# A change to a kernel

A Trainium2 kernel in raw Bass. Each change is traced through the code before it is run; then its result is given, and at the end why.

## The inputs

From the reference program:

~~~python
D_MODEL = 1024
BATCH = 1
SEQ = 1024
DEPTH = 1
N_MIXERS = 2
N_HGRN_LAYERS = (DEPTH + N_MIXERS - 1) // N_MIXERS
N_ATTN_LAYERS = (DEPTH - 1 + N_MIXERS - 1) // N_MIXERS
HGRN_HEAD_DIM = 128
HGRN_HEADS = D_MODEL // HGRN_HEAD_DIM
HGRN_CHUNK = 64
ATTN_HEADS = 16
ATTN_HEAD_DIM = D_MODEL // ATTN_HEADS
DILATED_GROUPS = ((128, 1), (512, 4), (2048, 16))
N_GROUPS = len(DILATED_GROUPS)
ATTN_BLOCK = 128
MLP_HIDDEN = 4 * D_MODEL
NORM_EPS = 1e-6
MIX_WIDTH = D_MODEL
CONV_WIDTH = MIX_WIDTH // 2
CONV_GROUPS = 8
CONV_K = 3
RET_WIDTH = MIX_WIDTH - CONV_WIDTH
RET_HEADS = 4
RET_HEAD_DIM = RET_WIDTH // RET_HEADS
RET_CHUNK = 128
ROPE_BASE = 10000.0
D_FF = 4 * D_MODEL
IN_COLS = 3 * CONV_WIDTH + 4 * RET_WIDTH
_drawn_inputs = setup_inputs
def setup_inputs(seed=0):
    out = dict(first_inputs(seed))
    for name, value in second_inputs(seed + 1).items():
        if name != "x":
            out[name + "_2"] = value
    return out
def setup_inputs(seed=0):
    import zlib
    import numpy as np
    out = dict(_drawn_inputs(seed))
    spreads = {}
    factors = {'hgrn_out_norm': 3.254, 'ret_norm_g_2': 3.215, 'norm_mlp': 2.721, 'conv_norm_g_2': 2.883}
    for name, (base, spread) in spreads.items():
        noise = np.random.default_rng([zlib.crc32(name.encode()), seed]).standard_normal(out[name].shape)
        drawn = base * np.exp(spread * noise) if base else spread * noise
        out[name] = __import__('jax').numpy.asarray(drawn.astype(out[name].dtype))
    for name, factor in factors.items():
        out[name] = (out[name] * factor).astype(out[name].dtype)
    return out
~~~

## The kernel

This version passes the check below. Parts that the changes do not touch are left out, as marked.

~~~python
from contextlib import ExitStack
import numpy as np
import concourse.bass as bass
from concourse import mybir
ALU = mybir.AluOpType
ACT = mybir.ActivationFunctionType
F32 = mybir.dt.float32
F32R = mybir.dt.float32r
U8 = mybir.dt.uint8
P = 128
D = 1024
S = 1024
KT = D // P
HALF = 512
NH = S // HALF
BLK = 128
NB = S // BLK
# ... lines 18 to 23 left out
HEADS1 = D // P
HEADS2 = 4
CONV_TILES = 4
# ... lines 27 to 36 left out
X_WINO = 4
B12 = 7
SWAPPED = (T2, T3, T4)
# ... lines 40 to 63 left out
T_NORM4 = T_NORM3 + 2
# ... lines 65 to 73 left out
        first = T_HGRN if n == 1 else T_HGRN2 + len(HG_ORDER) * (n - 2)
# ... lines 75 to 90 left out
    n, stride, first = step
# ... lines 92 to 97 left out
    n, stride, first = step
# ... lines 99 to 101 left out
def build(nc, stream, x_t, gains, conv_w, lower_bound, head_rows, head_scalars, rope, ident_in, ones_in, masks_in, x_park, op_park, out_t):
    with ExitStack() as ctx:
        cursor = [(nc.sbuf_base + 2047) // 2048 * 2048]
        def place(name, shape, dtype=F32, at=None):
            size = int(np.prod(shape[1:])) * (1 if dtype == U8 else 4)
# ... lines 107 to 114 left out
        def sem(name):
            return ctx.enter_context(nc.semaphore(name))
        KB = 1024
        at_x, at_r0, at_r1 = room(32 * KB), room(88 * KB), room(64 * KB)
        x_res = place("x_res", [P, KT, S], at=at_x)
# ... lines 120 to 130 left out
        sq_sum = place("sq_sum", [P, NH, HALF], at=at_sum)
# ... lines 132 to 134 left out
        work = place("work", [P, 4, HALF], at=at_work)
# ... lines 136 to 141 left out
        ident = place("ident", [P, P])
        ones = place("ones", [P, 3])
        gain = place("gain", [P, 9, KT])
        lb = place("lb", [P, 5, KT])
        cw = place("cw", [P, 3, CONV_TILES])
        tok_rms = place("tok_rms", [P, 2, NB, 2])
        G_MIX1, G_MLP1, G_MIX2, G_MLP2, G_FINAL, G_OUT1, G_OUT2, G_END1, G_END1_MIX2 = range(9)
# ... lines 149 to 153 left out
        def h_part(b, query, half=None):
# ... lines 155 to 190 left out
        for op, m, half in ((B11, 4, 0), (T1, 4, 1), (B21, 6, 0), (B22, 6, 1)):
# ... lines 192 to 223 left out
        prod_ps = ctx.enter_context(nc.psum_tensor("prod_ps", [P, 4, HALF], F32))
        side_ps = ctx.enter_context(nc.psum_tensor("side_ps", [P, 2, S], F32))
# ... lines 226 to 237 left out
        evac = sem("evac")
        side_done = sem("side_done")
# ... lines 240 to 244 left out
        x_landed = [[sem(f"x{half}_landed{k}") for k in range(KT)] for half in range(NH)]
# ... lines 246 to 249 left out
        x_parked = [sem(f"x_parked{n}") for n in range(len(SWAPPED))]
        x_back = [sem(f"x_back{n}") for n in range(len(SWAPPED))]
        op_parked = sem("op_parked")
        op_back = [sem(f"op_back{n}") for n in range(len(SWAPPED))]
# ... lines 254 to 274 left out
        sq_ready = sem("sq_ready")
        norm_sum = sem("norm_sum")
        var_ready = sem("var_ready")
        root_ready = sem("root_ready")
# ... lines 279 to 286 left out
        rms_widened = sem("rms_widened")
        states_ready = sem("states_ready")
        o_kept = sem("o_kept")
        o_normed = sem("o_normed")
        o_squared = sem("o_squared")
        v_t_ready = sem("v_t_ready")
# ... lines 293 to 298 stand in the diff
        banks = [prod_ps[:, n] for n in range(4)] + [side_ps[:, 0, 0:HALF], side_ps[:, 0, HALF:S]]
        inv_ps = side_ps[:, 1]
        near_banks = [banks[n] for n in (0, 1, 2, 3)]
        far_banks = [banks[n] for n in (4, 1, 5, 3)]
        bank_a, bank_b, bank_c = [banks[4], banks[2]], banks[5], banks[3]
        near_h = [stage[:, n] for n in range(4)]
        far_h = [op_raw[B21 + n // 2][:, n % 2] for n in range(4)]
        def plain_h(m):
            return [plain_raw[:, m + n % 2, (n // 2) * HALF:(n // 2 + 1) * HALF] for n in range(4)]
        Y_ORDER = SWAPPED + (T1,)
        PLAIN_ORDER = [piece for m in range(0, KT, 2) for piece in ((m, 0), (m + 1, 1), (m, 1), (m + 1, 0))]
        H_ORDER = (B11, T1, T2, B21, B22, T3, T4)
        def square_home(m, half):
            if m < X_WINO:
                return x_sq[:, half]
            if m < KT - 1:
                return x_raw[:, m + 1, half * HALF:(half + 1) * HALF]
            return stage[:, 0] if half else last_sq[:]
        early_product = side_ps[:, 0, HALF:S]
# ... lines 318 to 325 stand in the diff
            def load_unit(u, slot):
                sp.dma_start(w_raw[:, slot], stream[bass.ds(u, 1)].rearrange("u p k m -> (u p) k m")
                             ).then_inc(w_landed[slot], 16)
            def load_units(first, end):
                with sp.Fori(first // 2, end // 2) as i:
                    for slot in range(2):
                        sp.wait_ge(w_split, i * 2 + (slot - 1))
                        load_unit(i * 2 + slot, slot)
            def load_first(u, part):
                ks = slice(part * KT // 4, (part + 1) * KT // 4)
                sp.dma_start(w_raw[:, u, ks], stream[u, :, ks]).then_inc(first_landed[u][part], 16)
            def load_x(half, k):
                tok = slice(half * HALF, (half + 1) * HALF)
                sp.dma_start(x_in[:, k, tok], x_t[k, :, tok]).then_inc(x_landed[half][k], 16)
# ... lines 340 to 347 left out
            sp.dma_start(ones[:], ones_in).then_inc(tables_in, 16)
            sp.dma_start(ident[:], ident_in).then_inc(tables_in, 16)
            sp.dma_start(masks_f32[:], masks_in).then_inc(tables_in, 16)
            load_units(2, U_OUT1)
            sp.wait_ge(side_done, hgrn_step(HEADS1 + 1, "back") + 1)
            def load_next(u, slot):
                sp.wait_ge(w_split, u - 1)
# ... lines 355 to 357 left out
            def park_x(n):
                sp.dma_start(x_park[n], two(n)).then_inc(x_parked[n], 16)
            def fetch_x(n):
                sp.dma_start(two(n), x_park[n]).then_inc(x_back[n], 16)
            def mlp(u_before, u0, index):
                first_group, first_up = index * GROUPS[0], index * UP_PAIRS
                def park_new(n):
                    sp.wait_ge(evac, 2 * (u_before + 2 * n + 2))
                    park_x(n)
                def fetch_behind(g, r, u, n):
                    if n < 2:
                        sp.wait_ge(up_prod, at(g, 14, 7 * (first_up + r) + (3, 5)[n]))
                    else:
                        sp.wait_ge(prod, at(g, 16, 2 * (u0 + u) + 4))
                    fetch_x(n)
                def swap(g, n):
                    sp.wait_ge(down_taken, at(g, PAIR_PRODUCTS, first_group * PAIR_PRODUCTS + pair_index(n, "P4")))
                    park_x(n)
                def fetch_op(g, n):
                    sp.wait_ge(x_parked[n], at(g, 16, 16 * (index * PARKS[0] + 2)))
                    sp.dma_start(swapped[n][:].bitcast(F32), op_park[n].rearrange("p a (k t) -> p a k t", k=2)).then_inc(op_back[n], 16)
# ... lines 379 to 404 left out
                sp.wait_ge(y_ready, 4 * index + 4)
                for n in range(len(SWAPPED)):
                    sp.dma_start(op_park[n].rearrange("p a (k t) -> p a k t", k=2), swapped[n][:].bitcast(F32)).then_inc(op_parked, 16)
                sp.wait_ge(op_parked, 16 * len(SWAPPED) * (index + 1))
                groups, down = GROUPS[index], PLAIN_DOWN[index]
                with sp.Fori(0, groups - 1) as g:
# ... lines 411 to 414 left out
                for n in range(len(SWAPPED)):
# ... lines 416 to 418 left out
                        fetch_behind(groups, 3, 6, n)
            for k in range(KT):
                u = U_OUT1 + k
                sp.wait_ge(w_split, u - 1)
                load_unit(u, u % 2)
                sp.dma_start(x_res[:, k], x_t[k]).then_inc(x_again[k], 16)
# ... lines 425 to 436 stand in the diff
                pool.wait_ge(w_landed[slot], (u - slot) * 8 + 16)
                if slot_free is not None:
                    pool.wait_ge(*slot_free)
                elif not (isinstance(u, int) and u < 2):
                    pool.wait_ge(prod, u * 2 - 2)
# ... lines 442 to 444 left out
                for part in range(4):
                    ks = slice(part * KT // 4, (part + 1) * KT // 4)
                    low = nc.gpsimd.tensor_tensor(w_lo[:, slot, ks], w_raw[:, slot, ks],
                                                  w_hi[:, slot, ks].bitcast(F32), ALU.subtract)
                low.then_inc(w_split, 1)
            def split_after_late_start(u, slot, seen):
                pool.wait_ge(w_landed[slot], (u - slot) * 8 + 16)
                pool.wait_ge(tiles_used, seen)
                early, last = slice(0, KT - 1), slice(KT - 1, KT)
# ... lines 454 to 458 left out
                nc.gpsimd.tensor_copy(w_hi[:, slot, last], w_raw[:, slot, last]).then_inc(high_made, 1)
                pool.drain()
                nc.gpsimd.tensor_tensor(w_lo[:, slot, last], w_raw[:, slot, last],
                                        w_hi[:, slot, last].bitcast(F32), ALU.subtract).then_inc(w_split, 1)
            def split_third():
# ... lines 464 to 468 left out
                for part in range(4):
                    ks = slice(part * KT // 4, (part + 1) * KT // 4)
# ... lines 471 to 507 left out
            def split_both(u, q, s2_ahead=False):
# ... lines 509 to 516 left out
                for n in range(2):
                    for slot in range(2):
                        ks = slice(4 + 2 * n, 6 + 2 * n)
# ... lines 520 to 554 left out
            for u in range(2):
                for part in range(4):
                    ks = slice(part * KT // 4, (part + 1) * KT // 4)
                    pool.wait_ge(first_landed[u][part], 16)
                    high = nc.gpsimd.tensor_copy(w_hi[:, u, ks], w_raw[:, u, ks])
# ... lines 560 to 565 left out
                    low = nc.gpsimd.tensor_tensor(w_lo[:, u, ks], w_raw[:, u, ks], w_hi[:, u, ks].bitcast(F32),
# ... lines 567 to 571 left out
            split_after_late_start(U_OUT1 + 2, 0, 1)
            split_after_late_start(U_OUT1 + 3, 1, 2)
            split_units(U_OUT1 + 4, U_MLP1)
            split_mlp(U_MLP1, 0)
            split_units(U_MLP1 + PLAIN_DOWN[0] + 2, U_OUT2 + 2)
            split_after_late_start(U_OUT2 + 2, 0, 3)
# ... lines 578 to 583 stand in the diff
                if half == 0:
                    pe.wait_ge(w_split, u + 1)
                if not (isinstance(u, int) and u < 2):
                    pe.wait_ge(evac, u * 2 + (half - 3))
            def tiles(slot, half, region, ks, count=None, into=None):
                into = prod_ps[:, 2 * slot + half] if into is None else into
                act = slice(half * HALF, (half + 1) * HALF)
                for k in ks:
                    if count is not None:
                        pe.wait_ge(*count(k, half))
                    w_h, w_l = w_hi[:, slot, k], w_lo[:, slot, k]
                    a_h, a_l = hi[region][:, k, act], lo[region][:, k, act]
                    nc.tensor.matmul(into, w_h, a_h, start=(k == 0), stop=False)
                    nc.tensor.matmul(into, w_h, a_l, start=False, stop=False)
                    last = nc.tensor.matmul(into, w_l, a_h, start=False, stop=(k == KT - 1))
                return last
            def product(u, slot, half, region, count=None, mid=None):
                begin(u, slot, half)
                tiles(slot, half, region, range(KT // 2), count)
                if mid is not None:
                    mid()
                tiles(slot, half, region, range(KT // 2, KT), count).then_inc(prod, 1)
            def by_tile_then_half(ready, before):
                return lambda k, half: (ready, before + (2 * k + half + 1))
            def late_start(u, region, count, after):
                for b in range(4):
                    begin(u + b // 2, b // 2, b % 2)
                    last = tiles(b // 2, b % 2, region, range(KT - 1), count)
                    if b % 2:
                        last.then_inc(tiles_used, 1)
                    for step in after[b]:
                        step()
                for b in range(4):
                    tiles(b // 2, b % 2, region, [KT - 1], count).then_inc(prod, 1)
# ... lines 618 to 622 left out
            def pair_free(step):
                if not (isinstance(step, int) and step < 2):
                    pe.wait_ge(side_taken[step_pair(step)], earlier_uses(step))
                return step_pair(step)
            def taken_from(step):
                pe.wait_ge(side_taken[step_pair(step)], earlier_uses(step, 2))
            def all_taken(step):
# ... lines 630 to 632 left out
            def blocks_128(pair, lhs, rhs, n=NB):
                for c in range(n):
                    mm = nc.tensor.matmul(side_ps[:, pair, c * BLK:(c + 1) * BLK], lhs(c), rhs(c),
                                          start=True, stop=True)
                mm.then_inc(side_done, 1)
            def turn(pair, src):
                for c in range(NB):
                    mm = nc.tensor.transpose(side_ps[:, pair, c * BLK:(c + 1) * BLK], src(c), ident[:])
                mm.then_inc(side_done, 1)
            def block_of(x):
                return lambda c: x[:, c * BLK:(c + 1) * BLK]
            def outputs(pair, v, scores, state, q):
                for c in range(NB):
                    dst = side_ps[:, pair, c * BLK:(c + 1) * BLK]
                    mm = nc.tensor.matmul(dst, scores[:, c], v[:, c], start=True, stop=(c == 0))
                    if c > 0:
                        mm = nc.tensor.matmul(dst, q(c), state[:, c],
                                              start=False, stop=True)
                mm.then_inc(side_done, 1)
            def sums(pair, squares, groups=slice(0, 1), chunks=range(NB), finished=True):
                n = groups.stop - groups.start
                for c in chunks:
                    mm = nc.tensor.matmul(side_ps[:, pair, c * n:(c + 1) * n], squares[:, c * BLK:(c + 1) * BLK],
                                          ones[:, groups], start=True, stop=True)
                if finished:
                    mm.then_inc(side_done, 1)
            def spread(pair, which=0, wide=None, chunks=range(NB)):
                for c in chunks:
                    src = tok_rms[:, which, c, 0:1].to_broadcast([P, P]) if wide is None else wide[:, c]
                    mm = nc.tensor.transpose(side_ps[:, pair, c * BLK:(c + 1) * BLK], src, ident[:])
                mm.then_inc(side_done, 1)
            flat_sum = sq_sum[:].rearrange("p h t -> p (h t)")
            flat_sum_g = sq_sum_g[:].rearrange("p h t -> p (h t)")
            def norm_sums(t, count, total=flat_sum, chunks=range(NB)):
                all_taken(t)
                pe.wait_ge(norm_sum, count)
# ... lines 669 to 680 left out
            def hgrn_iteration(n, par, mid_start=False, i=None):
# ... lines 682 to 686 left out
                def level(number, h, b):
# ... lines 688 to 694 left out
                    size = (1 << number) // 2
                    for j in range(NB // 2):
# ... lines 697 to 699 left out
                        mm = nc.tensor.matmul(side_ps[:, pair, j * BLK:(j + 1) * BLK], h_mix[:, j], moving,
# ... lines 701 to 752 left out
            def tiles_as_split(u, count):
                for k in range(KT):
# ... lines 755 to 758 left out
                    last = tiles(u, 0, 0, [k], count)
# ... lines 760 to 762 left out
            tiles(0, 1, 0, range(KT), x_count).then_inc(prod, 1)
            tiles(1, 1, 0, range(KT)).then_inc(prod, 2)
# ... lines 765 to 770 left out
            tiles(0, 0, 0, range(KT - 2, KT), into=early_product).then_inc(prod, 1)
# ... lines 772 to 790 left out
            def wino(into, slot, which, operand, first):
                for kk in range(2):
                    w_h, w_l = weight(slot, which, kk)
                    a_h, a_l = operand[0][:, kk], operand[1][:, kk]
                    nc.tensor.matmul(into, w_h, a_h, start=first and kk == 0, stop=False, skip_group_check=not first)
                    nc.tensor.matmul(into, w_h, a_l, start=False, stop=False, skip_group_check=not first)
                    mm = nc.tensor.matmul(into, w_l, a_h, start=False, stop=kk == 1, skip_group_check=not first)
                return mm
# ... lines 799 to 823 stand in the diff
                        nc.tensor.matmul(into, w_h, a_h, start=k == 0, stop=False)
# ... lines 825 to 838 stand in the diff
                for n in (0, 2, 3):
                    piece(n, (0, 1), h_count)
                pe.wait_ge(evac, 2 * u - 2)
                piece(1, (0, 1), h_count)
                for n in range(4):
# ... lines 844 to 858 stand in the diff
                    pe.wait_ge(w_parts, at(g, 4 * GROUP_PAIRS, 4 * (first_pair + q) + part))
                def free(g, p, name):
                    pe.wait_ge(down_taken, at(g, PAIR_PRODUCTS, first_group * PAIR_PRODUCTS + pair_index(p, name)))
                def ready(g, op):
                    pe.wait_ge(s_ready, at(g, 7, 7 * first_group + H_ORDER.index(op) + 1))
                def first(g, p):
                    parts(g, 5 + p, 1)
                    if p == 0:
                        ready(g, B11)
                        pe.wait_ge(evac, at(g, 16, 2 * (u0 + 4)))
# ... lines 869 to 871 left out
                def fourth(g, p):
                    u = u0 + 6 + p
                    pe.wait_ge(w_split, at(g, 8, u + 1))
                    pe.wait_ge(evac, at(g, 16, 2 * u + 2))
# ... lines 876 to 910 left out
                def upper(into, i, half, first, start, mid=None):
                    act = slice(half * HALF, (half + 1) * HALF)
                    for kk in range(KT - X_WINO):
# ... lines 914 to 923 left out
                        mm = nc.tensor.matmul(into, w_l, a_h, start=False, stop=kk == KT - X_WINO - 1,
                                              skip_group_check=not first)
# ... lines 926 to 928 left out
                def first_up_pair(u, into, after_p3, after_p7):
# ... lines 930 to 932 left out
                    pe.wait_ge(evac, 2 * u - 2)
# ... lines 934 to 936 left out
                    pe.wait_ge(evac, 2 * u - 1)
# ... lines 938 to 957 left out
                def up_pair(g, r, q, u, into, both_split=True, new=False, behind_down=False, fetched=False, in_last=None):
# ... lines 959 to 989 left out
                    bank = b_u
                    both(S2, T2, False, 3, y_wait=1).then_inc(up_prod, 1)
                    bank = b_w
                    both(A12, B21, True, None).then_inc(up_prod, 1)
                    copied(g, r, 3)
                    bank = b_u
                    both(S3, T3, False, 4, y_wait=2).then_inc(up_prod, 1)
                    copied(g, r, 2)
                    bank = b_v
# ... lines 999 to 1068 left out
            def ret_iteration(n, par, first=False):
# ... lines 1070 to 1073 left out
                count = by_tile_then_half(u_ready, 48) if first else None
# ... lines 1075 to 1128 left out
            roots = HEADS1 + HEADS2 + CONV_TILES + 3
            mlp(U_MLP2, 1, 80, 2 * KT, T_NORM3, 5, roots + 1)
        @block.vector
        def _(dve):
            def tokens(half):
                return slice(half * HALF, (half + 1) * HALF)
            def bank(slot, half):
                return prod_ps[:, 2 * slot + half]
            def wait_prod(u, half):
                dve.wait_ge(prod, u * 2 + (half + 1))
            def done_step(step):
                dve.wait_ge(side_done, step_number(step) + 1)
                return side_ps[:, step_pair(step)]
            def taken(step):
                return side_taken[step_pair(step)]
            def factor(t, chunks=slice(0, NB)):
                nc.vector.tensor_scalar(one_norm[:, chunks], done_step(t)[:, chunks], 1.0 / D, EPS,
                                        ALU.mult, ALU.add).then_inc(taken(t), 1)
                dve.drain()
                nc.vector.reciprocal(one_norm[:, chunks], one_norm[:, chunks]).then_inc(var_ready, 1)
# ... lines 1149 to 1159 left out
            def add_squares(half, slot, total, count):
                dve.wait_ge(sq_ready, count)
                return nc.vector.tensor_tensor(total[:, half], total[:, half], work[:, slot], ALU.add)
# ... lines 1163 to 1431 left out
            def advance_to_mlp(u0, index, gain_row, high_before, sq_before, t_norm, reload=False):
# ... lines 1433 to 1484 left out
                for n, (op, other) in enumerate(((T2, T1), (T3, B12))):
                    dve.wait_ge(x_parked[n], 16 * (index * PARKS[0] + 1))
                    for kk in range(2):
                        part = nc.vector.scalar_tensor_tensor(
# ... lines 1489 to 1513 left out
                def take(g, p, name, m, half, src):
                    if name == "P1" and p < len(SWAPPED):
                        dve.wait_ge(x_back[p], at(g, 16, 16 * (index * PARKS[0] + 1)))
                    dve.wait_ge(down_prod, at(g, PAIR_PRODUCTS, first_group * PAIR_PRODUCTS + pair_index(p, name)))
                    nc.vector.tensor_tensor(x_res[:, m, tokens(half)], src, x_res[:, m, tokens(half)],
                                            ALU.add).then_inc(down_taken, 1)
# ... lines 1520 to 1556 left out
                def sums(g, u, slot, free=None):
                    if free is None:
                        free = prod, at(g, 16, 2 * (u0 + u) - 2)
                    weight_sums(at(g, 64, (u0 + u - slot) * 8 + 16), free, slot)
# ... lines 1561 to 1697 left out
            def rotated(dst, u, slot, half):
                tok = tokens(half)
# ... lines 1700 to 1712 left out
            def ret_states(n):
# ... lines 1714 to 1716 left out
                for c in range(1, NB - 1):
                    dve.drain()
                    last = nc.vector.scalar_tensor_tensor(
# ... lines 1720 to 1737 left out
            def ret_iteration(n, par, first=False):
# ... lines 1739 to 1774 left out
                turned = done_step(step).rearrange("p (c k) -> p c k", c=NB)
                for odd in range(2):
                    last = nc.vector.tensor_scalar(r_k_t[:, odd::2], turned[:, odd::2],
# ... lines 1778 to 1807 left out
            def conv_factor(j):
                t = T_CONV + 2 * j
                nc.vector.tensor_scalar(tok_rms[:, 0].rearrange("p c g -> p (c g)"),
                                        done_step(t)[:, 0:2 * NB], 1.0 / CONV_GROUP, EPS,
                                        ALU.mult, ALU.add).then_inc(taken(t), 1)
                dve.drain()
                nc.vector.reciprocal(tok_rms[:, 0], tok_rms[:, 0]).then_inc(var_ready, 1)
            def conv_widen(j):
                dve.wait_ge(root_ready, HEADS1 + HEADS2 + 4 + j)
# ... lines 1817 to 1819 left out
            def conv_y(j):
                t, tile = T_CONV + 2 * j + 1, HEADS2 + j
                nc.vector.scalar_tensor_tensor(o_keep[:], o_keep[:], gain[:, G_OUT2, tile:tile + 1],
                                               done_step(t), ALU.mult, ALU.mult).then_inc(taken(t), 1)
# ... lines 1824 to 1835 left out
            for j in range(CONV_TILES):
# ... lines 1837 to 1855 left out
                for tap in (1, 2):
                    dve.drain()
                    nc.vector.scalar_tensor_tensor(conv_t[:], conv_u[:, tap:tap + S], cw[:, tap, j:j + 1],
                                                   conv_t[:], ALU.mult, ALU.add)
                for half in range(NH):
# ... lines 1861 to 1866 left out
                dve.drain()
                dve.sem_inc(o_kept, 1)
            conv_factor(CONV_TILES - 1)
            conv_widen(CONV_TILES - 1)
            conv_y(CONV_TILES - 1)
            advance_to_mlp(U_OUT2, 1, G_MLP2, 80, 64, T_NORM3)
# ... lines 1873 to 1924 stand in the diff
            act.dma_start(gain[:, 0:8], gains).then_inc(gains_in, 16)
            act.dma_start(lb[:, 0], lower_bound).then_inc(params_in, 16)
            act.dma_start(cw[:], conv_w).then_inc(params_in, 16)
            act.dma_start(r_c1[:], head_scalars).then_inc(params_in, 16)
            def tokens(half):
                return slice(half * HALF, (half + 1) * HALF)
            act.wait_ge(warm, 1)
            nc.scalar.activation(sig[:, 1, 0:8], sig[:, 0, 0:8], ACT.Square)
            act.wait_ge(gains_in, 16)
            def high_part(src, m, half, gain_row):
                nc.scalar.activation(hi[0][:, m, tokens(half)], src[:, m, tokens(half)], ACT.Copy,
                                     scale=gain[:, gain_row, m:m + 1]).then_inc(u_high, 1)
            def first_square(n):
                if n >= 4:
                    act.wait_ge(sq_added, n - 3)
                nc.scalar.activation(work[:, n % 4], x_in[:, n % KT, tokens(n // KT)], ACT.Square).then_inc(sq_ready, 1)
# ... lines 1941 to 1951 left out
            def root(count, view):
                act.wait_ge(var_ready, count)
                nc.scalar.activation(view, view, ACT.Sqrt).then_inc(root_ready, 1)
            for half in range(NH):
                act.wait_ge(prod, half + 1)
                nc.scalar.activation(h_v_t[0][:, tokens(half)], prod_ps[:, half], ACT.Copy).then_inc(evac, 1)
            root(1, one_norm)
            act.wait_ge(side_done, T_NORM0 + 2)
            nc.scalar.activation(inv_rms[:, HALF:S], side_ps[:, 1, HALF:S], ACT.Copy).then_inc(half_spread, 1)
            def sigmoid_g(u0, h, half):
                act.wait_ge(evac, 2 * (u0 + h) + half + 1)
                nc.scalar.activation(sig[:, half], g_in[:, half], ACT.Sigmoid).then_inc(g_sig, 1)
            def high_y(h, half, y_before):
                act.wait_ge(y_full, y_before + 2 * h + half + 1)
                nc.scalar.activation(hi[1][:, h, tokens(half)], g_in[:, half], ACT.Copy).then_inc(u_high, 1)
            def squares_o(count):
                act.wait_ge(o_kept, count - HEADS1)
                nc.scalar.activation(o_sq[:], o_keep[:], ACT.Square).then_inc(o_squared, 1)
            def gather(b, head, number):
# ... lines 1971 to 1976 left out
                nc.scalar.activation(mix[:, :, :, 1], second[:, :, 1, :, 1], ACT.Copy).then_inc(level_mixed, 1)
            def done_step(step):
                act.wait_ge(side_done, step_number(step) + 1)
                return side_ps[:, step_pair(step)]
# ... lines 1981 to 1990 left out
            def take_o(n, i=None, par=0):
                step = hgrn_step(n, "o", i, par)
                o = done_step(step)
                nc.scalar.activation(o_sq[:], o, ACT.Square).then_inc(o_squared, 1)
                nc.scalar.activation(o_keep[:], o, ACT.Copy).then_inc(taken(step), 1)
            def take_back(n, i=None, par=0):
                step = hgrn_step(n, "back", i, par)
                o_at = ho[:, n - 2] if isinstance(n, int) else ho[:, bass.ds(n - 2, 1)].rearrange("p a s -> p (a s)")
                nc.scalar.activation(o_at, done_step(step), ACT.Copy).then_inc(taken(step), 1)
                act.drain()
                act.sem_inc(heads_back, 1)
            def hgrn_iteration(n, par, i=None):
# ... lines 2003 to 2008 left out
                def q_sigmoid(half):
                    act.wait_ge(evac, g + (half + 5))
# ... lines 2011 to 2092 left out
            def advance(u0, make_operand, gain_row, with_gain=False):
                for m in range(KT):
                    for half in range(NH):
# ... lines 2096 to 2101 left out
                        if with_gain:
                            nc.scalar.activation(work[:, slot + 1], x_res[:, m, tokens(half)], ACT.Square,
                                                 scale=gain[:, G_END1, m:m + 1]).then_inc(sq_ready, 1)
# ... lines 2105 to 2123 left out
            def advance_to_mlp(u0, index, gain_row):
# ... lines 2125 to 2129 left out
                def scale(m, half):
                    op = (B21, B22)[half] if m >= 2 else (B11, T3)[half]
                    nc.scalar.activation(xop_raw[op][:, m % 2], x_res[:, m, tokens(half)], ACT.Copy,
                                         scale=gain[:, gain_row, m:m + 1]).then_inc(x_scaled, 1)
# ... lines 2134 to 2159 left out
            def mlp(u0, index, count, finish):
# ... lines 2161 to 2204 left out
                def summed(g, q, n):
                    return at(g, 2 * GROUP_PAIRS, 2 * (first_pair + q) + n)
# ... lines 2207 to 2273 left out
                def scale_new():
                    row = (G_MLP1, G_MLP2)[index]
                    for op, m, half in ((B11, 4, 0), (B12, 4, 1), (B21, 6, 0)):
                        for kk in range(2):
                            part = nc.scalar.activation(y_raw[op][:, kk], x_res[:, m + kk, tokens(half)], ACT.Copy,
                                                        scale=gain[:, row, m + kk:m + kk + 1])
# ... lines 2280 to 2318 left out
                def plain_high(n, h):
                    m = n // 4 * 2
                    k, half = PLAIN_ORDER[n]
                    nc.scalar.activation(hi[1][:, k, tokens(half)], h[2 * half + k - m], ACT.Copy).then_inc(h_high, 1)
# ... lines 2323 to 2362 left out
            with act.Fori(0, HEADS2 - 1) as n:
                ret_head(n)
            for half in range(NH):
                sigmoid_g(U_G2, 0, half)
                high_y(0, half, 2 * HEADS1)
            squares_o(HEADS1 + HEADS2)
            sigmoid_g(U_G2, 1, 0)
            root(HEADS1 + HEADS2 + 3, one_norm)
# ... lines 2371 to 2373 left out
            for h in range(2, HEADS2):
                for half in range(NH):
                    sigmoid_g(U_G2, h, half)
                    high_y(h, half, 2 * HEADS1)
            for j in range(CONV_TILES):
                squares_o(HEADS1 + HEADS2 + 1 + j)
                root(HEADS1 + HEADS2 + 4 + j, tok_rms[:, 0])
                act.wait_ge(y_full, 2 * (HEADS1 + HEADS2 + 1 + j))
                nc.scalar.activation(hi[1][:, HEADS2 + j], o_keep[:], ACT.Copy).then_inc(u_high, 2)
# ... lines 2383 to 2394 stand in the diff
    later = ("P1", "P5", "P4 of last", "P6", "P2", "P3")
    if name == "P4":
        return len(first) + len(later) * p + 3 if p < PAIRS - 1 else PAIR_PRODUCTS
    return first.index(name) + 1 if p == 0 else len(first) + len(later) * (p - 1) + later.index(name) + 1
def level_masks():
    s, t = np.arange(BLK)[:, None], np.arange(BLK)[None, :]
    out = np.zeros((BLK, 2, LEVELS - 1, BLK), np.float32)
    for n in range(LEVELS - 1):
        h = 1 << n
        mask = (s // (2 * h) == t // (2 * h)) & (s % (2 * h) < h) & (t % (2 * h) >= h)
        out[:, 0, n], out[:, 1, n] = mask, mask.T
    return out
def retention_constants():
    scale = np.float32(P ** -0.5)
    idx = np.arange(BLK, dtype=np.float32)
    rows = np.zeros((P, HEADS2, 4 * BLK), np.float32)
    scalars = np.zeros((P, HEADS2, 3), np.float32)
    for h in range(HEADS2):
        log_gamma = np.log(np.float32(1.0) - np.float32(2.0) ** np.float32(-5.0 - h))
# ... lines 2414 to 2424 left out
    half = P // 2
# ... lines 2426 to 2433 left out
def kernel(**inputs):
# ... lines 2435 to 2479 left out
    ones = np.zeros((P, 3), np.float32)
    ones[:, 0] = 1.0
    for g in range(2):
        ones[g * CONV_GROUP:(g + 1) * CONV_GROUP, 1 + g] = 1.0
    arrays = {
        "stream": stream,
        "x_t": np.ascontiguousarray(a["x"][0][TOKEN_AT].T).reshape(KT, P, S),
        "gains": np.ascontiguousarray(gains),
        "conv_w": np.ascontiguousarray(a["conv_w_2"].reshape(3, CONV_TILES, P).transpose(2, 0, 1)),
        "lower_bound": np.ascontiguousarray(by_tile(a["hgrn_lower_bound"][0])),
# ... lines 2490 to 2492 left out
        "ident": np.eye(P, dtype=np.float32),
        "ones": ones,
        "masks": level_masks(),
    }
    nc = bacc.Bacc("TRN2", target_bir_lowering=False, num_devices=1, dynamic_dma_scratch_size=1024)
    args = [nc.dram_tensor(n, v.shape, mybir.dt.from_np(v.dtype), kind="ExternalInput").ap()
            for n, v in arrays.items()]
    out_t = nc.dram_tensor("out_t", (KT, P, S), F32, kind="ExternalOutput").ap()
# ... lines 2501 to 2507 stand in the diff
~~~

## The check

Each version is built for the chip and then run in the instruction-level simulator with its race detector on. The run must end, and the outputs must be finite and agree with the reference within bounds. A version can fail by a data race, a semaphore race, a deadlock, NaN or inf, wrong values, a read of memory that it has not written, or a refusal by the build. The simulator fills memory that was never written with NaN and refuses most reads of bytes that still belong to an earlier tile. The race detector takes semaphore waits and drains, with what follows from them, as order. Queue order serves between TensorE's matmuls and transposes, except in the row-tile case below; on another engine it does not order a compute instruction's write after an earlier compute instruction's read, whatever the distance. It also counts as data races, when nothing orders them, two engines on one PSUM bank and 32-partition quadrant, reads included; two matmuls from different row tiles of one tiling mode into one bank and quadrant; and two Pool instructions in which different Q7 cores both read or both write the same 16 partitions, the cores being counted from each operand's start partition. A wait on an engine's compute instruction covers its earlier compute instructions. Most reads of SBUF or PSUM bytes last written under another tensor's name are refused, padding included.

## Change 1, to the kernel above

~~~diff
--- before.py
+++ after.py
@@ -293,6 +293,11 @@
         y_full = sem("y_full")
         heads_back = sem("heads_back")
         final_tile = sem("final_tile")
+        gained = sem("gained")
+        rms_copied = sem("rms_copied")
+        last_turned = sem("last_turned")
+        chunk_final = sem("chunk_final")
+        pool_final = sem("pool_final")
         stored = sem("stored")
         lb_step = sem("lb_step")
         one_norm = tok_rms[:, 0, :, 0]
@@ -318,8 +323,28 @@
         WARM_PRODUCTS = 2
         def half_chunks(half):
             return range(half * NB // 2, (half + 1) * NB // 2)
-        LAST_ORDER = [(m, half) for m in range(KT - 4) for half in range(NH)]
-        LAST_ORDER += [(m, half) for half in range(NH) for m in range(KT - 4, KT)]
+        QUARTER = HALF // 2
+        LAST_TILES = 4
+        LAST_ORDER = [(m, half * HALF, HALF) for m in range(KT - LAST_TILES) for half in range(NH)]
+        LAST_ORDER += [(m, first, size) for first, size in ((0, HALF), (HALF, QUARTER), (HALF + QUARTER, QUARTER))
+                       for m in range(KT - LAST_TILES, KT)]
+        WHOLE_PIECES = 2 * (KT - LAST_TILES) + LAST_TILES
+        NORM_CHUNKS = [range(0, 4), range(4, 6), range(6, 8)]
+        NORM_TOKENS = [slice(0, HALF), slice(HALF, HALF + QUARTER), slice(HALF + QUARTER, S)]
+        def last_home(n):
+            m, first, size = LAST_ORDER[n]
+            if n < WHOLE_PIECES:
+                return prod_ps[:, 2 * (m % 2) + first // HALF]
+            home = (1, 3, 0, 2)[n % LAST_TILES]
+            return prod_ps[:, home, first - HALF:first - HALF + size]
+        def last_home_was(n):
+            if n < WHOLE_PIECES:
+                m, first, _ = LAST_ORDER[n]
+                return [p for p in range(n) if LAST_ORDER[p][0] % 2 == m % 2 and LAST_ORDER[p][1] == first][-1]
+            return WHOLE_PIECES - LAST_TILES + (None, None, 2, 3)[n - WHOLE_PIECES] \
+                if WHOLE_PIECES + 2 <= n < WHOLE_PIECES + LAST_TILES else 2 * (KT - LAST_TILES) - 1
+        TURNED_TILES = 4
+        turned_homes = [banks[5], banks[1]]
         block = ctx.enter_context(nc.Block())
         @block.sync
         def _(sp):
@@ -425,12 +450,29 @@
             mlp(U_OUT1, U_MLP1, 0)
             load_units(U_MLP1 + PLAIN_DOWN[0] + 2, U_MLP2)
             mlp(U_OUT2, U_MLP2, 1)
-            for half in range(NH):
-                for k in range(KT):
-                    tok = slice(half * HALF, (half + 1) * HALF)
-                    sp.wait_ge(final_tile, half * KT + k + 1)
-                    sp.dma_start(out_t[k, :, tok], x_res[:, k, tok]).then_inc(stored, 16)
-            sp.wait_ge(stored, 16 * NH * KT)
+            def store(k, part):
+                tok = NORM_TOKENS[part]
+                sp.dma_start(out_t[k, :, tok], x_res[:, k, tok]).then_inc(stored, 16)
+            def store_two(k, part):
+                tok, ks = NORM_TOKENS[part], slice(k, k + 2)
+                sp.dma_start(out_t[ks, :, tok].rearrange("k p t -> p k t"), x_res[:, ks, tok]).then_inc(stored, 16)
+            for n in range(KT // 2):
+                sp.wait_ge(final_tile, n + 1)
+                store(n, 0)
+                sp.wait_ge(pool_final, n + 1)
+                store(KT // 2 + n, 0)
+            for n in range(KT // 2):
+                sp.wait_ge(final_tile, KT // 2 + 2 * n + 2)
+                store_two(2 * n, 1)
+            sp.wait_ge(chunk_final, 1)
+            store_two(0, 2)
+            sp.wait_ge(final_tile, KT + KT // 2 + 2)
+            store_two(TURNED_TILES, 2)
+            sp.wait_ge(chunk_final, 2)
+            store_two(2, 2)
+            sp.wait_ge(final_tile, KT + KT)
+            store_two(TURNED_TILES + 2, 2)
+            sp.wait_ge(stored, 16 * (KT + KT // 2 + 4))
         @block.gpsimd
         def _(pool):
             def split_unit(u, slot, slot_free=None):
@@ -578,6 +620,10 @@
             split_after_late_start(U_OUT2 + 3, 1, 4)
             split_units(U_OUT2 + 4, U_MLP2)
             split_mlp(U_MLP2, 1)
+            pool.wait_ge(rms_copied, 1)
+            for m in range(KT // 2, KT):
+                nc.gpsimd.tensor_tensor(x_res[:, m, 0:HALF], x_res[:, m, 0:HALF], work[:, 1], ALU.mult
+                                        ).then_inc(pool_final, 1)
         @block.tensor
         def _(pe):
             def begin(u, slot, half):
@@ -799,25 +845,44 @@
             x_op = list(zip(xop_hi, xop_lo))
             y_op = list(zip(y_hi, y_lo))
             h_op = list(zip(op_hi, op_lo))
-            def end_sums(half):
-                t = T_NORM4 + 2 * half
-                (pair_free if half else all_taken)(t)
-                pe.wait_ge(norm_sum, 6 + half)
-                sums(t % 2, flat_sum, chunks=half_chunks(half))
-            def end_spread(half):
-                t = T_NORM4 + 2 * half + 1
-                if half == 0:
+            def end_sums(part):
+                t = T_NORM4 + 2 * part
+                (pair_free if part else all_taken)(t)
+                pe.wait_ge(norm_sum, 6 + part)
+                sums(t % 2, flat_sum, chunks=NORM_CHUNKS[part])
+            def last_sums(squares, first, base):
+                for c in NORM_CHUNKS[2]:
+                    at_c = c * BLK - first
+                    mm = nc.tensor.matmul(side_ps[:, T_NORM4 % 2, c:c + 1],
+                                          squares[:, at_c:at_c + BLK], ones[:, 0:1],
+                                          start=base and c == NORM_CHUNKS[2][0], stop=not base, skip_group_check=True)
+                return mm
+            def end_base_sums():
+                pair_free(T_NORM4 + 4)
+                pe.wait_ge(norm_sum, 8)
+                last_sums(flat_sum, 0, True)
+            def end_last_sums():
+                pe.wait_ge(sq_ready, 80 + len(LAST_ORDER))
+                last_sums(work[:, 2 * (len(LAST_ORDER) % 2)], NORM_TOKENS[2].start, False).then_inc(side_done, 1)
+            def turn_chunk(n):
+                tok = slice(NORM_TOKENS[2].start + n * BLK, NORM_TOKENS[2].start + (n + 1) * BLK)
+                for m in range(TURNED_TILES):
+                    mm = nc.tensor.transpose(turned_homes[n][:, m * BLK:(m + 1) * BLK], x_res[:, m, tok], ident[:])
+                mm.then_inc(last_turned, 1)
+            def end_spread(part):
+                t = T_NORM4 + 2 * part + 1
+                if part == 0:
                     all_taken(t)
-                pe.wait_ge(root_ready, HEADS1 + HEADS2 + CONV_TILES + 5 + half)
-                spread(t % 2, chunks=half_chunks(half))
+                pe.wait_ge(root_ready, HEADS1 + HEADS2 + CONV_TILES + 5 + part)
+                spread(t % 2, chunks=NORM_CHUNKS[part])
             def last_down(u, h_count):
                 def piece(n, ks, count=None):
-                    m, half = LAST_ORDER[n]
-                    act = slice(half * HALF, (half + 1) * HALF)
-                    into = prod_ps[:, 2 * (m % 2) + half]
+                    m, first, size = LAST_ORDER[n]
+                    act = slice(first, first + size)
+                    into = last_home(n)
                     for k in ks:
                         if count is not None:
-                            pe.wait_ge(*count(k, half))
+                            pe.wait_ge(*count(k, first // HALF))
                         at_w = 4 * (m % 2) + k
                         w_h, w_l = w_hi[:, m // 2 % 2, at_w], w_lo[:, m // 2 % 2, at_w]
                         a_h, a_l = hi[1][:, k, act], lo[1][:, k, act]
@@ -825,14 +890,10 @@
                         nc.tensor.matmul(into, w_h, a_l, start=False, stop=False)
                         mm = nc.tensor.matmul(into, w_l, a_h, start=False, stop=k == WINO - 1)
                     return mm
-                def bank_of(n):
-                    m, half = LAST_ORDER[n]
-                    return m % 2, half
                 def whole(n):
-                    m, half = LAST_ORDER[n]
+                    m = LAST_ORDER[n][0]
                     pe.wait_ge(w_split, u + m // 2 + 1)
-                    ahead = [p for p in range(n) if bank_of(p) == bank_of(n)][-1]
-                    pe.wait_ge(evac, 2 * u + ahead + 1)
+                    pe.wait_ge(evac, 2 * u + last_home_was(n) + 1)
                     piece(n, range(WINO)).then_inc(prod, 1)
                 pe.wait_ge(w_split, u + 1)
                 pe.wait_ge(evac, 2 * u - 4)
@@ -844,15 +905,24 @@
                     piece(n, (2,), h_count)
                 for n in range(4):
                     piece(n, (3,), h_count).then_inc(prod, 1)
-                for n in range(4, 13):
+                first = WHOLE_PIECES
+                for n in range(4, first + 2):
                     whole(n)
                 end_sums(0)
-                whole(13)
+                whole(first + 2)
                 end_spread(0)
-                whole(14)
-                whole(15)
+                for n in range(first + 3, first + 6):
+                    whole(n)
                 end_sums(1)
+                whole(first + 6)
                 end_spread(1)
+                whole(first + 7)
+                end_base_sums()
+                pe.wait_ge(gained, KT)
+                turn_chunk(0)
+                end_last_sums()
+                turn_chunk(1)
+                end_spread(2)
             def mlp(u0, index, before, h_before, t_norm, count, roots):
                 first_group, first_up, first_pair = index * GROUPS[0], index * UP_PAIRS, index * MLP_PAIRS[0]
                 def parts(g, q, part):
@@ -1873,52 +1943,69 @@
             def last_advance(u0):
                 dve.drain()
                 nc.vector.memset(sq_sum[:], 0.0)
-                tokens_of = [slice(h * NB // 2, (h + 1) * NB // 2) for h in range(NH)]
+                all_sums = sq_sum[:].rearrange("p h t -> p (h t)")
                 def take(n):
-                    m, half = LAST_ORDER[n]
-                    if half == 0 and m % 2 == 0 and m < 2 * len(SWAPPED):
+                    m, first, size = LAST_ORDER[n]
+                    if first == 0 and m % 2 == 0 and m < 2 * len(SWAPPED):
                         dve.wait_ge(x_back[m // 2], 16 * sum(PARKS))
                     dve.wait_ge(prod, 2 * u0 + n + 1)
-                    nc.vector.tensor_tensor(x_res[:, m, tokens(half)], bank(m % 2, half),
-                                            x_res[:, m, tokens(half)], ALU.add).then_inc(evac, 1)
+                    nc.vector.tensor_tensor(x_res[:, m, first:first + size], last_home(n),
+                                            x_res[:, m, first:first + size], ALU.add).then_inc(evac, 1)
                 def add(n):
-                    if n and LAST_ORDER[n - 1][1] == LAST_ORDER[n][1]:
+                    _, first, size = LAST_ORDER[n]
+                    if n and LAST_ORDER[n - 1][1] == first:
                         dve.drain()
-                    add_squares(LAST_ORDER[n][1], 2 * ((n + 1) % 2), sq_sum, 81 + n)
-                def half_summed():
+                    dve.wait_ge(sq_ready, 81 + n)
+                    total = all_sums[:, first:first + size]
+                    nc.vector.tensor_tensor(total, total, work[:, 2 * ((n + 1) % 2), 0:size], ALU.add)
+                def summed():
                     dve.drain()
                     dve.sem_inc(norm_sum, 1)
-                def finals(half, tiles):
-                    t = T_NORM4 + 2 * half + 1
-                    rms = done_step(t)[:, tokens(half)]
+                def finals(part, tiles):
+                    rms = done_step(T_NORM4 + 2 * part + 1)[:, NORM_TOKENS[part]]
                     for m in tiles:
-                        nc.vector.scalar_tensor_tensor(
-                            x_res[:, m, tokens(half)], x_res[:, m, tokens(half)], gain[:, G_FINAL, m:m + 1],
-                            rms, ALU.mult, ALU.mult).then_inc(final_tile, 1)
-                first_half = 2 * KT - 4
-                for n in range(first_half):
+                        x = x_res[:, m, NORM_TOKENS[part]]
+                        nc.vector.scalar_tensor_tensor(x, x, gain[:, G_FINAL, m:m + 1], rms, ALU.mult, ALU.mult
+                                                       ).then_inc(final_tile, 1)
+                def variance(part):
+                    chunks = NORM_CHUNKS[part]
+                    factor(T_NORM4 + 2 * part, slice(chunks.start, chunks.stop))
+                first = WHOLE_PIECES
+                for n in range(first):
                     take(n)
                     if n:
                         add(n - 1)
-                add(first_half - 1)
-                half_summed()
-                take(first_half)
-                factor(T_NORM4, tokens_of[0])
-                add(first_half)
-                take(first_half + 1)
-                add(first_half + 1)
-                finals(0, range(0, 2))
-                take(first_half + 2)
+                add(first - 1)
+                summed()
+                take(first)
+                add(first)
+                take(first + 1)
+                add(first + 1)
+                variance(0)
+                take(first + 2)
+                add(first + 2)
+                finals(0, range(0, 1))
+                take(first + 3)
+                finals(0, range(1, 2))
+                add(first + 3)
+                summed()
                 finals(0, range(2, 3))
-                add(first_half + 2)
-                take(first_half + 3)
+                take(first + 4)
+                add(first + 4)
                 finals(0, range(3, 4))
-                add(first_half + 3)
-                half_summed()
-                finals(0, range(4, 6))
-                factor(T_NORM4 + 2, tokens_of[1])
-                finals(0, range(6, KT))
-                finals(1, range(KT))
+                take(first + 5)
+                variance(1)
+                add(first + 5)
+                take(first + 6)
+                finals(1, range(0, 1))
+                add(first + 6)
+                summed()
+                finals(1, range(1, 3))
+                take(first + 7)
+                finals(1, range(3, 5))
+                variance(2)
+                finals(1, range(5, KT))
+                finals(2, range(TURNED_TILES, KT))
             mlp(U_MLP2, 1, 2 * KT, T_NORM3, last_advance)
         @block.scalar
         def _(act):
@@ -2383,12 +2470,39 @@
             advance_to_mlp(U_OUT2, 1, G_MLP2)
             roots = HEADS1 + HEADS2 + CONV_TILES + 3
             def last_squares(u0):
-                for n, (m, half) in enumerate(LAST_ORDER):
+                def last_root(part):
+                    chunks = NORM_CHUNKS[part]
+                    root(roots + 2 + part, one_norm[:, chunks.start:chunks.stop])
+                def square(n):
+                    m, first, size = LAST_ORDER[n]
                     act.wait_ge(evac, 2 * u0 + n + 1)
-                    nc.scalar.activation(work[:, 2 * ((n + 1) % 2)], x_res[:, m, tokens(half)], ACT.Square
-                                         ).then_inc(sq_ready, 1)
-                    if m == KT - 1:
-                        root(roots + 2 + half, one_norm[:, half * NB // 2:(half + 1) * NB // 2])
+                    nc.scalar.activation(work[:, 2 * ((n + 1) % 2), 0:size], x_res[:, m, first:first + size],
+                                         ACT.Square).then_inc(sq_ready, 1)
+                    own = m < TURNED_TILES and first == HALF or m >= TURNED_TILES and first == 0
+                    if own:
+                        act.drain()
+                        x = x_res[:, m, NORM_TOKENS[2] if first else NORM_TOKENS[0]]
+                        nc.scalar.activation(x, x, ACT.Copy, scale=gain[:, G_FINAL, m:m + 1]).then_inc(gained, 1)
+                first = WHOLE_PIECES
+                for n in range(first + 2):
+                    square(n)
+                last_root(0)
+                square(first + 2)
+                act.wait_ge(side_done, T_NORM4 + 2)
+                nc.scalar.activation(work[:, 1], side_ps[:, (T_NORM4 + 1) % 2, 0:HALF], ACT.Copy).then_inc(rms_copied, 1)
+                for n in range(first + 3, first + 6):
+                    square(n)
+                last_root(1)
+                for n in range(first + 6, first + 8):
+                    square(n)
+                last_root(2)
+                act.wait_ge(last_turned, 2)
+                act.drain()
+                for c in range(2):
+                    tok = NORM_TOKENS[2]
+                    nc.scalar.activation(x_res[:, 2 * c:2 * c + 2, tok],
+                                         turned_homes[c].rearrange("p (k t) -> p k t", k=2), ACT.Copy,
+                                         scale=tok_rms[:, 0, NORM_CHUNKS[2].start + c, 0:1]).then_inc(chunk_final, 1)
             mlp(U_MLP2, 1, roots + 1, last_squares)
 def pair_index(p, name):
     first = ("P1", "P5", "P6", "P2", "P3")
@@ -2501,7 +2615,11 @@
     parks = [nc.dram_tensor(name, (len(SWAPPED), P, 2, S), F32).ap() for name in ("x_park", "op_park")]
     build(nc, *args, *parks, out_t)
     got = run_bass_kernel_spmd(nc, [arrays], core_ids=[0]).results[0]["out_t"]
-    by_place = np.ascontiguousarray(np.asarray(got).reshape(D, S).T)
+    got = np.array(got).reshape(KT, P, S)
+    last, chunks, tiles = 3 * S // 4, 2, 4
+    turned = got[:tiles, :, last:].reshape(chunks, 2, P, tiles // 2, BLK)
+    got[:tiles, :, last:] = turned.transpose(1, 3, 4, 0, 2).reshape(tiles, P, S - last)
+    by_place = np.ascontiguousarray(got.reshape(D, S).T)
     out = np.empty_like(by_place)
     out[TOKEN_AT] = by_place
     return out.reshape(1, S, D)
~~~

### Trace

1. Hunks in order.
   - New semaphores `gained`, `rms_copied`, `last_turned`, `chunk_final`, `pool_final`.
   - `LAST_ORDER` becomes (tile, first token, size), with `last_home`, `last_home_was`, three norm parts and `turned_homes` = `banks[5]`, `banks[1]`.
   - Sync: stores by part, 16 from the first part, 4 double ones from the second, 4 from the third.
   - Pool: multiplies `x_res` tiles 4..7, tokens 0:512, by `work[:, 1]`.
   - PE: three sums and spreads, a split last sum, and two transposed chunks.
   - Vector: `take`, `add`, `finals`, `variance` rescheduled.
   - Scalar: gain scaling, an rms copy out of PSUM, and scaled copies of the turned chunks.
   - Host: un-transposes the turned quarter.

2. `LAST_ORDER` by hand: n=0..7 are tiles 0..3 by half. n=8..11 are tiles 4..7 at first=0, n=12..15 the same tiles at 512 with size 256, and n=16..19 at 768. `WHOLE_PIECES` = 12 and the length is 20. `last_home`: n=8..11 use banks 0, 2, 0, 2. n=12..15 use banks 1, 3, 0, 2 at columns 0:256, and n=16..19 the same banks at 256:512.

3. Does n=16 write bank 1 while Vector still reads n=12 from it? `last_home_was(16)` is 7, so `whole(16)` alone does not wait for that take. Before it, PE runs `end_spread(0)`, which waits for the first `last_root`. Scalar issues that root after `square(13)`, which waits `evac` 2*u0+14. Takes 12 and 13 are therefore finished, which covers n=16 and n=17. For n=18 and 19, `end_sums(1)` comes first and waits `norm_sum` 7, raised after takes 14 and 15. n=12 and 13 wait for take 7, the last user of banks 1 and 3 having been 5 and 7. n=14 and 15 wait for takes 10 and 11. The product banks are ordered.

4. Square slots: `square(n)` writes slot `2*((n+1)%2)`, last read by `add(n-2)`. In the Vector order each `take(n)` follows `add(n-2)`, for example add(14) before take(16), and the `evac` wait covers it. `last_sums` for n=19 reads slot `2*(20%2)` = 0, and `square(19)` writes slot 0. With first=768 the offsets are 0 and 128, inside the 256 written columns.

5. Split sum accumulation: `start=base and c == 6` is set on column 6 only. It clears the bits of the bank, so column 7 without start overwrites. The Trainium skill's PSUM page gives that rule: without the flag, a clear bit means overwrite and a set bit means add. The later pass then adds to both columns. `pair_free(T_NORM4 + 4)` protects the earlier variance read. The values are right.

6. In-place scaling on Scalar: `act.drain()` stands between the square's read and the `ACT.Copy` write. `gained` gets 4 increments from tiles 0..3 at first=512 and 4 from tiles 4..7 at first=0, so 8 = KT. Pool starts after `rms_copied`, which follows the squares and scalings of n=8..11. Its SBUF operands are legal and ordered.

7. Who reads the first spread? `spread(t % 2, chunks=NORM_CHUNKS[0])` writes columns 0:512 of the pair of T_NORM4+1, one whole bank; call it bank E. Scalar reads it with `nc.scalar.activation(work[:, 1], side_ps[:, (T_NORM4 + 1) % 2, 0:HALF], ACT.Copy)` after waiting `side_done` at T_NORM4 + 2. Vector reads the same columns in `finals(0, range(0, 1))` through `done_step(T_NORM4 + 1)`, which waits for the same step. Are the two readers ordered by something else?
   - Vector before Scalar: Scalar's last wait on Vector before the copy is `evac` for n=14, raised by `take(first + 2)`, before `finals(0, 0)`. It gives no order.
   - Scalar before Vector: the last Vector wait on Scalar before `finals(0, 0)` is in `add(first + 2)`, for `square(14)`, which precedes the copy. Then come finals tile 0, take(15) and finals tile 1. Only `add(15)` waits for `square(15)`, which follows the copy.
   So finals tiles 0 and 1 are unordered with the Scalar copy, on one bank and all quadrants. The check counts reads against reads between two engines. The Trainium skill's PSUM page also says a ScalarE read with a VectorE read on one bank and quadrant raises the collision. This is a fault.

8. The third spread: `end_spread(2)` writes chunks 6 and 7, columns 768:1024 of that pair. `finals(1, ...)` reads columns 512:768 of the same pair. Both lie in one 512-column bank. PE waits only for `root_ready` of part 2. That root follows `variance(2)`, and Vector runs `finals(1, range(5, KT))` after `variance(2)`. Neither `gained` nor `sq_ready` covers those three reads, since all squares depend at most on take(19). `end_spread` calls `all_taken` for part 0 only. PE writes and three Vector reads on one bank are thus unordered: a second fault. The old code spread its two halves into different banks, so it did not meet this.

9. Turned chunks: bank 1 was last read by take(16), covered when PE waits for all 20 squares. `banks[5]` is the upper half of pair 0. The parity of T_NORM4 is not settled by printed lines; if it is even, spreads use pair 1 and this bank is idle. The two faults above do not depend on the parity, since both parties use the same pair. Scalar's copies wait `last_turned` 2 before reading.

10. Stores: increments are 8 singles, 4 doubles of part 1 and 4 doubles of part 2, which gives 16 DMAs, equal to `KT + KT // 2 + 4`. `final_tile` counts 4 + 8 + 4 = 16 = KT + KT. No wait exceeds its supply, and `turn_chunk(0)` needs only squares issued well before. No deadlock appears.

11. Weighing: the arithmetic, counts and slots close. Two PSUM bank conflicts do not. The first met is Scalar's rms copy against Vector's finals for tiles 0 and 1, both released by the same `side_done` value. Next is the third spread against finals of part 1, tiles 5..7. Neither has a wait or drain giving an order, so the forecast is that the race detector reports a data race.

Verdict before the run: it fails with a data race (chance of passing: 5 in 100).

### Result

The version failed with a data race.

~~~text
PsumBankConflict: PSUM bank conflict (core 0): Activation READ(side_ps) and the earlier DVE READ(side_ps) both use PSUM bank 6, partitions 0-31, and nothing orders them: the earlier instruction is DVE instruction #2240 and engine Activation is only synchronized with DVE instructions through #2238.
Prior Instruction I-13099 : DVE TensorScalarPtr wait:S[side_done]>=148 out=[dt.float32@x_res_49_set:[[8192, 128], [1, 512]]] in=[dt.float32@x_res_49_set:[[8192, 128], [1, 512]], dt.float32@gain_71_set+32:[[72, 128], [1, 1]], dt.float32@side_ps_set+1024:[[2048, 128], [1, 512]]] op0=AluOpType.mult reverse0=False op1=AluOpType.mult reverse1=False apply_transpose=False is_tensor_scalar_addr=False is_scalar_tensor_tensor=True is_tensor_tensor_scan=False negate_second_output=False  update:S[final_tile]++1
Current Instruction I-14928 : ACT Activation wait:S[side_done]>=148 out=[dt.float32@work_62_set+512:[[2048, 128], [1, 512]]] in=[dt.float32@side_ps_set+1024:[[2048, 128], [1, 512]], 0, 1, 0] func=ActivationFunctionType.Copy  update:S[rms_copied]++1
~~~

## Trying a fix

Step 7 found it: bank 6 is `side_ps[:, 1, 0:HALF]`; DVE #2240 is a `finals(0, ...)` read, I-14928 the copy raising `rms_copied`, both released at `side_done` 148. Vector must wait for the copy; step 8's third spread must wait for `final_tile`.

~~~diff
--- before.py
+++ after.py
@@ -923,4 +923,5 @@
                 end_last_sums()
                 turn_chunk(1)
+                pe.wait_ge(final_tile, KT + KT // 2)
                 end_spread(2)
             def mlp(u0, index, before, h_before, t_norm, count, roots):
@@ -1985,4 +1986,5 @@
                 take(first + 2)
                 add(first + 2)
+                dve.wait_ge(rms_copied, 1)
                 finals(0, range(0, 1))
                 take(first + 3)
~~~

The copy needs only take(14), square(14) and the first spread, all ahead of the new Vector wait, so no cycle arises. `final_tile` reaches 4 + 8 = 12 before `finals(2, ...)`, and those twelve need only the first two spreads, so PE's wait ends and protects bank 7. Other banks, slots and counts appear ordered. Left-out step helpers and a hidden fault remain the main risk; a pass is likely. Chance of passing: 88 in 100.

The patched version passed the check.

The run confirms that the patched version passes the check; it was not run on a chip. `dve.wait_ge(rms_copied, 1)` cures the reported conflict by ordering the two reads. The wait on `final_tile` orders bank 7, but no run reported that conflict or tested the hunk alone. The first part's finals no longer overlap the Scalar copy, nor the third spread the second part's finals; the rest of the change stays. The twelve finals need more than the first two spreads: the last three stand behind `variance(2)`, which waits for the third part's sum. PE issues that sum in `end_last_sums`, before the new wait, so the wait still closes no cycle.

## Why change 1 failed

The deciding rule is that two engines on one PSUM bank and 32-partition quadrant need an order, reads included; the stated check and the Trainium skill's PSUM page both give it. The same rule covers the third spread, a PE write beside Vector reads. Before the change only Vector read the first spread, and the two halves were spread into different banks.

On a chip the skill's page records a collision error and mostly wrong read data when such reads overlap, so a run could be harmed; not run there.

The trace in hindsight. Step 7 decided it. One false count: step 1, "16 from the first part"; the first part has 8 stores, as step 10 recounts, and 16 is the total. Step 9 left the parity of T_NORM4 open; the wait of 148 = T_NORM4 + 2 gives 146, even, so the spreads use pair 1 and `banks[5]` lies in the other pair. Step 8's second fault follows from the code, but the first run stopped before it could show. The patched version orders it with the wait for 12 finals, 4 of the first part and 8 of the second.

To carry over. When a change gives a PSUM result a second reader on another engine, or splits a spread so that a new part lands in a bank still being read, look for a wait, or a chain of waits, that orders the two engines on that bank and 32-partition quadrant; a shared wait on the producer does not order the readers.
